# A change to a kernel

A Trainium2 kernel in raw Bass. Each change is traced through the code before it is run; then its result is given, and at the end why.

## The inputs

From the reference program:

~~~python
D_MODEL = 1024
BATCH = 1
SEQ = 512
DEPTH = 2
DEC_BATCH = 8
DEC_SEQ = 16
PAST_LEN = 256
CHUNK = 64
WINDOW = 128
WINDOW_CHUNKS = WINDOW // CHUNK
H_A = 8
KV_A = 2
G_A = H_A // KV_A
HD_A = 64
H_B = 8
Q_LORA = 384
KV_LORA = 256
NOPE_B = 64
ROPE_B = 32
HALF_B = ROPE_B // 2
V_B = 64
ROPE_THETA = 10000.0
N_BUCKETS = 32
MAX_DISTANCE = 128
D_FF = int(math.ceil(8 * D_MODEL / 3 / 256)) * 256
EPS = 1e-6
QBLOCK = 128
NEG = -1e30
SPLITS = [H_A * HD_A, KV_A * HD_A, KV_A * HD_A, Q_LORA, KV_LORA, ROPE_B, D_MODEL, D_MODEL]
D_IN = sum(SPLITS)
SPLIT_IDX = [int(i) for i in np.cumsum(SPLITS)[:-1]]
kernel_name = 'hybrid_swa_sink_mla_streaming_step'
_drawn_inputs = setup_inputs
def setup_inputs(seed: int = 0) -> dict:
    key = jax.random.key(seed)
    ks = jax.random.split(key, 24)
    def nrm(i, shape, scale):
        return jax.random.normal(ks[i], shape, jnp.float32) * scale
    wrows = min(WINDOW, PAST_LEN)
    return {
        'x_prompt': nrm(0, (BATCH, SEQ, D_MODEL), 1.0),
        'x_sample': nrm(1, (DEC_BATCH, DEC_SEQ, D_MODEL), 1.0),
        'cache_a_k': nrm(2, (DEPTH, DEC_BATCH, wrows, KV_A, HD_A), 1.0),
        'cache_a_v': nrm(3, (DEPTH, DEC_BATCH, wrows, KV_A, HD_A), 1.0),
        'cache_b_ckv': nrm(4, (DEPTH, DEC_BATCH, PAST_LEN, KV_LORA), 1.0),
        'cache_b_kpe': nrm(5, (DEPTH, DEC_BATCH, PAST_LEN, ROPE_B), 1.0),
        'rel_table': nrm(6, (N_BUCKETS, H_A), 0.5),
        'g_mix': 1.0 + nrm(7, (DEPTH, D_MODEL), 0.01),
        'w_in': nrm(8, (DEPTH, D_MODEL, D_IN), D_MODEL ** -0.5),
        'sink_a': nrm(9, (DEPTH, H_A), 0.5),
        'g_cq': 1.0 + nrm(10, (DEPTH, Q_LORA), 0.01),
        'w_uq': nrm(11, (DEPTH, Q_LORA, H_B * (NOPE_B + ROPE_B)), Q_LORA ** -0.5),
        'g_ckv': 1.0 + nrm(12, (DEPTH, KV_LORA), 0.01),
        'w_ukv': nrm(13, (DEPTH, KV_LORA, H_B * (NOPE_B + V_B)), KV_LORA ** -0.5),
        'w_oa': nrm(14, (DEPTH, H_A * HD_A, D_MODEL), (H_A * HD_A) ** -0.5),
        'w_ob': nrm(15, (DEPTH, H_B * V_B, D_MODEL), (H_B * V_B) ** -0.5),
        'w_out': nrm(16, (DEPTH, D_MODEL, D_MODEL), D_MODEL ** -0.5),
        'g_ffn': 1.0 + nrm(17, (DEPTH, D_MODEL), 0.01),
        'w_gate': nrm(18, (DEPTH, D_MODEL, D_FF), D_MODEL ** -0.5),
        'w_up': nrm(19, (DEPTH, D_MODEL, D_FF), D_MODEL ** -0.5),
        'w_down': nrm(20, (DEPTH, D_FF, D_MODEL), D_FF ** -0.5),
        'g_final': 1.0 + nrm(21, (D_MODEL,), 0.01),
    }
def setup_inputs(seed=0):
    import zlib
    import numpy as np
    out = dict(_drawn_inputs(seed))
    spreads = {}
    factors = {'g_mix': 5.52,
     'sink_a': 64.0,
     'g_cq': 8.0,
     'g_ckv': 5.74,
     'g_ffn': 5.419,
     'g_final': 30.078}
    for name, (base, spread) in spreads.items():
        noise = np.random.default_rng([zlib.crc32(name.encode()), seed]).standard_normal(out[name].shape)
        drawn = base * np.exp(spread * noise) if base else spread * noise
        out[name] = __import__('jax').numpy.asarray(drawn.astype(out[name].dtype))
    for name, factor in factors.items():
        out[name] = (out[name] * factor).astype(out[name].dtype)
    return out
~~~

## The kernel

This version passes the check below. Parts that the changes do not touch are left out, as marked.

~~~python
import math
from contextlib import ExitStack
import numpy as np
import concourse.bass as bass
from concourse import mybir
F32 = mybir.dt.float32
F32R = mybir.dt.float32r
ALU = mybir.AluOpType
ACT = mybir.ActivationFunctionType
AX = mybir.AxisListType
P = 128
D_MODEL, DEPTH = 1024, 2
SEQ, DEC_BATCH, DEC_SEQ, PAST = 512, 8, 16, 256
CHUNK, WINDOW = 64, 128
KV_A, G_A, HD_A = 2, 4, 64
H_B, NOPE, ROPE, V_B = 8, 64, 32, 64
Q_LORA, KV_LORA = 384, 256
D_FF = 2816
# ... lines 19 to 22 left out
HALF = T // 2
KD = D_MODEL // P
KQ, KC = Q_LORA // P, KV_LORA // P
N_CHUNK = SEQ // CHUNK
N_QT = SEQ // P
QK_B = NOPE + ROPE
SCALE_A, SCALE_B = HD_A**-0.5, QK_B**-0.5
SEEN = PAST - (PAST // CHUNK - 1) * CHUNK
KEYS_A = SEEN + DEC_SEQ
KEYS_B = PAST + DEC_SEQ
REL = 192
FF_PASSES = [5, 4, 4, 4, 5]
FF_LEAD = 4
PAIRS = D_FF // P - FF_LEAD
KH = KD // 2
A11, S2, A12, S3, S1, A22, S4 = range(7)
N_IN = 12
GATES = 2 * KD
GATES_A = 1 + N_CHUNK // 2 + DEC_BATCH // 4
# ... lines 42 to 45 left out
UNIT_MERGE = UNIT_GB + GATES - GATES_A + 1
# ... lines 47 to 50 left out
TILE_UQ = N_IN
# ... lines 52 to 59 left out
TILES = TILE_DOWN + KD * len(FF_PASSES)
# ... lines 61 to 66 left out
CREDIT = 2
J_A, J_SA, J_B, J_SB = 0, N_CHUNK, N_CHUNK + DEC_BATCH, N_CHUNK + DEC_BATCH + N_QT * H_B
JOBS = J_SB + DEC_BATCH
O_SA, O_B = N_CHUNK, N_CHUNK + DEC_BATCH
O_SB = O_B + N_QT
# ... lines 72 to 81 stand in the diff
        return GATE_B + 5, j - J_B - 2 * H_B, 1
    if j >= J_SB:
        return GATES - 2, j - J_SB, 1
# ... lines 85 to 90 left out
    return part[0] if part and part[1] + part[2] == KD else None
def gate_unit(g, block=0):
    if g < GATES_A:
# ... lines 94 to 100 stand in the diff
def nhi_count(l, k, n):
    return l * 4 * KH + 2 * LOW_ORDER.index((k, 2 * ((n - 1) // 2))) + (n - 1) % 2 + 1
def pass_pairs(p):
# ... lines 104 to 168 left out
def build(nc, io):
    with ExitStack() as ctx:
# ... lines 171 to 179 left out
        def sem(name):
            return ctx.enter_context(nc.semaphore(name))
# ... lines 182 to 214 left out
        vwin = at("vwin", [P, N_CHUNK, P], F32, B0 + 24 * T)
# ... lines 216 to 226 left out
        va_c = at("va_c", [KEYS_A, DEC_BATCH, P], F32, D0 + 2048)
# ... lines 228 to 238 left out
        pT = at("pT", [P, 2, 512], F32, H0 + 4096)
# ... lines 240 to 297 left out
        acc = ctx.enter_context(nc.psum_tensor("acc", [P, 2, 2, 512], F32))
        psS = ctx.enter_context(nc.psum_tensor("psS", [P, 2, 512], F32))
        psU = ctx.enter_context(nc.psum_tensor("psU", [P, 2, 512], F32))
        psT, psO = psU[:, 0, :], psU[:, 1, :]
        bank = [psS[:, 0, :], psS[:, 1, :], psT, psO]
# ... lines 303 to 314 left out
        acc_full, s_evac = sem("acc_full"), sem("evacuated")
# ... lines 316 to 330 left out
        s_scored, s_maxed, s_exped, s_probs = sem("scored"), sem("maxed"), sem("exped"), sem("probs_ready")
        s_turned, s_pT, s_pv, s_o = sem("probs_turned"), sem("pT_copied"), sem("pv_done"), sem("o_copied")
# ... lines 333 to 350 left out
        s_p1, s_u2, s_u3, s_c22, s_last_two = sem("p1_copied"), sem("u2_ready"), sem("u3_ready"), sem("c22_ready"), sem("c21_c12_ready")
        s_silu_a, s_silu_b, s_times, s_ahi = sem("silu_first"), sem("silu_second"), sem("act_times"), sem("act_hi_ready")
        dve_chain = sem("dve_chain")
# ... lines 354 to 360 stand in the diff
            return acc[:, m % 2, :, 0:HALF]
        def rows_of(t, k, n):
            return t[k % 2][:, 2 * n:2 * n + 2, :]
# ... lines 364 to 369 left out
        def wait_alone(engine, sem_, value):
            engine.wait_ge(sem_, value)
            engine.sem_inc(waits_counted, 1)
        block = ctx.enter_context(nc.Block())
        @block.sync
        def _(sp):
# ... lines 376 to 404 left out
            sp.dma_start(io["rel_rows"].rearrange("h (q r) -> h q r", r=REL),
                         rel_row[:, :].unsqueeze(1).to_broadcast([8, CHUNK, REL])).then_inc(rel_stored, 16)
            load(AHEAD_RAW, AHEAD_RAW % 2)
            sp.wait_ge(rel_stored, 16)
            for h in range(8):
                bands = io["rel_rows"][h, CHUNK - 1:CHUNK - 1 + CHUNK * (REL - 1)].rearrange("(q r) -> q r", r=REL - 1)
                hh = h % 2
                sp.dma_start(bias_p[hh * CHUNK:(hh + 1) * CHUNK, h // 2, :], bands[:, 0:WINDOW]).then_inc(bias_loaded, 16)
                sp.dma_start(bias_s[h * DEC_SEQ:(h + 1) * DEC_SEQ, :], bands[0:DEC_SEQ, 0:KEYS_A]).then_inc(bias_loaded, 16)
            for l in range(DEPTH):
                for n in range(AHEAD_RAW + (1 if l == 0 else 0), AHEAD_RAW + 4):
                    load(l * UNITS + n, n % 2)
                sp.wait_ge(s_evac, l * TILES + (CREDIT + 1))
                sp.dma_start(ka_c[:, :, :], io["ka_c"][l]).then_inc(acache_loaded, 16)
                sp.dma_start(va_c[0:SEEN, :, :], io["va_c"][l]).then_inc(acache_loaded, 16)
# ... lines 420 to 423 left out
                def store_gate(g):
                    sp.wait_ge(s_sig, l * GATES + (g + 1))
                    sp.dma_start(io["gates"][l * GATES + g], gate[:, g % 2, :]).then_inc(gates_stored[g % 2], 16)
                for n in range(N_IN + 2, UNIT_UQ + 3):
# ... lines 428 to 430 left out
                    if n == N_IN + 6:
                        wait_alone(sp, s_kpe, l + 1)
                        sp.wait_ge(s_evac, l * TILES + (CREDIT + N_IN))
# ... lines 434 to 454 left out
                sp.wait_ge(s_evac, l * TILES + (CREDIT + TILE_MERGE))
# ... lines 456 to 460 left out
                for b in range(DEC_BATCH):
                    s = b % 4
                    if b >= 4:
                        sp.wait_ge(s_scored, l * JOBS + (J_SB + b - 3))
                    sp.dma_start(cb_t[:, s, :, 0:PAST], io["cb_t"][l * DEC_BATCH + b]).then_inc(bcache_loaded[s], 16)
                    sp.dma_start(cb_p[0:ROPE, s, 0:PAST], io["cb_p"][l * DEC_BATCH + b]).then_inc(bcache_loaded[s], 16)
                    if b == 0 or b >= 4:
                        sp.wait_ge(s_pv, l * JOBS + (J_SB + b - 3 if b else J_SB))
# ... lines 469 to 477 left out
                def gates_back(c):
# ... lines 479 to 482 left out
                    for q in range(2):
                        sp.wait_ge(gates_stored[q], l * (8 * GATES) + 16 * (c + 1))
                        sp.dma_start(tmp[2 * (c % 2) + q][:, :], io["gates"][l * GATES + (2 * c + q)]).then_inc(gates_in[c % 2], 16)
# ... lines 486 to 525 left out
        def _(pool):
# ... lines 527 to 544 left out
            def sums(l, i):
# ... lines 546 to 548 left out
                src = raw[raw_of(i)]
# ... lines 550 to 576 left out
        def _(act):
            sqr, sqt = Signal(s_sq, 5 + 2 * KD, KD), Signal(s_sqrt, 4)
            def high(l, k, i=None, each=0, cols=KD * P, tiles_done=None):
                slot, pair = k % 2, k // 2
                loaded = l * (16 * UNITS // 2) + 16 * (pair + 1)
                used = l * UNITS + k
                if i is not None:
                    loaded, used = loaded + i * (8 * each), used + i * each
                act.wait_ge(w_loaded[slot], loaded)
                if tiles_done is None:
                    act.wait_ge(w_started, used)
                else:
                    act.wait_ge(acc_full, l * TILES + tiles_done)
                act.activation(w_hi[:, slot, 0:cols], w_raw[:, slot, 0:cols], ACT.Copy).then_inc(s_w_hi, 1)
# ... lines 591 to 636 left out
            def lead_root(l):
# ... lines 638 to 642 left out
                act.activation(two(rstd[:, :]), psS[:, :, 0:HALF], ACT.Copy).then_inc(s_lead_copied, 1)
                high(l, UNIT_FF + 2)
            def lead_silu(l, t):
                act.wait_ge(s_evac, l * TILES + (CREDIT + TILE_FF + 2 * t + 1))
                act.activation(half_p1[0][:, :], half_p1[0][:, :], ACT.Silu).then_inc(s_silu, 1)
            def lead_high(l, t):
                act.wait_ge(s_evac, l * TILES + (CREDIT + TILE_FF + 2 * t + 2))
# ... lines 650 to 741 left out
            def exps(l, j, parts, width, src, with_sink):
                act.wait_ge(s_maxed, l * JOBS + (j + 1))
                s = j % 2
                for i in range(parts):
                    last = act.activation(width(probs, s, i), src(i), ACT.Exp, bias=nm[:, s, i:i + 1],
# ... lines 747 to 750 left out
            def turn(l, j, pieces):
                act.wait_ge(s_turned, l * JOBS + (j + 1))
# ... lines 753 to 760 stand in the diff
                    lo = CHUNK if j == 0 else 0
                    part = lambda t, s, i: free3(t[:, s, :])[:, i, lo:]
                    exps(l, j, 4, part, lambda i: part(probs, j % 2, i), True)
                else:
                    part = lambda t, s, i: t[:, s, 0:KEYS_A]
                    exps(l, j, 1, part, lambda i: probs[:, j % 2, 0:KEYS_A], True)
            def turn_a(l, j):
                rows = CHUNK if j == 0 else P
                turn(l, j, [(rows, slice(0, 512))] if j < J_SA else [(KEYS_A, slice(0, P))])
            def out_a(l, j):
# ... lines 771 to 781 stand in the diff
                exps(l, j, 1, lambda t, s, i: t[:, s, 0:nk], lambda i: score_bank(j)[:, 0:nk], False)
            def turn_b(l, j):
                if j < J_SB:
                    turn(l, j, [(P, slice(0, ((j - J_B) // H_B + 1) * P))])
                else:
                    turn(l, j, [(P, slice(0, PAST)), (DEC_SEQ, slice(PAST, PAST + P))])
            def out_b(l, j):
                if j < J_SB:
                    t, h = divmod(j - J_B, H_B)
                    if h == H_B - 1:
                        out_copy(l, j, obT[:, :, t * P:(t + 1) * P], free3(psO))
                else:
                    b = j - J_SB
                    out_copy(l, j, o_lat[:, :, :, b * DEC_SEQ:(b + 1) * DEC_SEQ],
                             psO[:, 0:KC * P].rearrange("p (a h q) -> p a h q", a=KC, q=DEC_SEQ))
# ... lines 797 to 802 stand in the diff
                    if j + 1 < last:
                        exp(l, j + 1)
                    if j == first and lead == GATE_B:
                        high(l, gate_unit(lead) + 1)
                    turn(l, j)
                    if j == first:
                        sigmoid(l, lead)
                    else:
                        out(l, j - 1)
                        if gate_ended(j - 1) is not None:
                            sigmoid(l, gate_ended(j - 1))
                    if gate_started(j) is not None:
                        high(l, gate_unit(gate_started(j)) + 1)
                out(l, last - 1)
                if gate_ended(last - 1) is not None:
                    sigmoid(l, gate_ended(last - 1))
            for l in range(DEPTH):
                sqr.layer(l)
                sqt.layer(l)
                for m in range(N_IN):
                    if m == 0:
                        act.wait_ge(acc_full, l * TILES + 1)
                        high(l, AHEAD_HI)
                        for j in range(2):
                            act.wait_ge(acc_full, l * TILES + (j + 1))
                            act.activation(two(cq_raw[:, j, :]), acc2(j), ACT.Copy).then_inc(s_evac, 1)
                        root(l, 0, psS, rstd, D_MODEL, 1 + AHEAD_HI)
                    elif m == 1:
                        act.wait_ge(s_cq_scaled, l * 2 + 1)
                        sqr.fire(act.activation(sum_c[:, :], cq_raw[:, 0, :], ACT.Square))
                    elif m in (2, 3):
                        if m == 2:
                            act.wait_ge(s_cq_scaled, l * 2 + 2)
                        else:
                            act.wait_ge(s_evac, l * TILES + (CREDIT + m))
                        sqr.fire(act.activation(sq[:, (m - 1) % 2, :], cq_raw[:, m - 1, :], ACT.Square))
                    elif m == 4:
                        act.wait_ge(stat_done, l * 4 + 2)
                    if m in (4, 5):
                        act.wait_ge(s_evac, l * TILES + (CREDIT + m))
# ... lines 843 to 845 left out
                    if 1 < m < N_IN - 1:
                        high(l, m + AHEAD_HI)
                    if m == 4:
                        root(l, 1, psS, rstd_q, Q_LORA)
                for r in range(4):
                    act.wait_ge(s_vprep, l * 4 + (r + 1))
                    if r < 2:
                        act.activation(vwin[:, 4 * r:4 * r + 4, :], free3(bank[r]), ACT.Copy).then_inc(s_vprep_c, 1)
                    else:
# ... lines 855 to 861 stand in the diff
                        high(l, UNIT_UQ + u + 1)
                    if t >= 2:
                        act.wait_ge(acc_full, l * TILES + (TILE_UQ + t + 1))
                        act.activation(two(qB[0:NOPE, 2 * (t - 2) + 1, :]), acc2(t)[NOPE:P], ACT.Copy,
                                       scale=SCALE_B).then_inc(s_nope, 1)
                high(l, UNIT_UKV + 1)
                for c in range(H_B // 2):
                    act.wait_ge(acc_full, l * TILES + (TILE_UK + c + 1))
                    act.activation(kB[0:NOPE, 2 * c + 1, :], acc[NOPE:P, c % 2, 0, :], ACT.Copy).then_inc(s_kcopy, 1)
                high(l, UNIT_GB)
                jobs(l, J_B, J_SB, exp_b, turn_b, out_b, GATE_B)
                high(l, gate_unit(GATE_SB) + 1)
                for r in range(8):
                    if r == 4:
                        high(l, gate_unit(GATE_SB) + 2)
# ... lines 877 to 890 left out
                act.activation(obT[:, :, SEQ:T], free3(psS[:, 0, :]), ACT.Copy).then_inc(s_obs_c, 1)
# ... lines 892 to 899 left out
                act.wait_ge(gates_stored[0], l * (8 * GATES) + 8 * GATES)
                act.wait_ge(gates_stored[1], l * (8 * GATES) + 8 * GATES)
                for c in range(KD):
                    high(l, UNIT_OUT + c + AHEAD_HI)
                    act.wait_ge(s_evac, l * TILES + (CREDIT + TILE_OUT + c + 1))
# ... lines 905 to 914 left out
                if True:
                    if l == DEPTH - 1:
# ... lines 917 to 919 left out
                        for c in range(KD):
                            if c < KD - 2:
                                high(l, unit + c + 2, cols=n_k * P)
                            for n, (t0, t1) in enumerate([(0, T)] if c < KD - 1 else [(0, CUT), (CUT, T)]):
                                if c < KD - 1:
                                    act.wait_ge(s_evac, l * TILES + (CREDIT + tile + c + 1))
# ... lines 926 to 934 left out
                    else:
                        for c in range(KD):
                            high(l, unit + c + 2, cols=(n if c < KD - 2 else KD) * P)
                            act.wait_ge(s_evac, l * TILES + (CREDIT + tile + c + 1))
# ... lines 939 to 952 left out
            def copy_spread(part):
                t0, t1 = RANGES[part]
                act.wait_ge(s_spread_again, part + 1)
                act.activation(rstd[:, t0:t1], acc[:, 0, part, 0:t1 - t0], ACT.Copy).then_inc(spread_copied, 1)
# ... lines 957 to 965 left out
        def _(pe):
            def unit_ready(n):
                pe.wait_ge(s_w_lo, n + 1)
            def tile_free(m):
                pe.wait_ge(s_evac, m + 1)
            def reduce_sum(src, dst):
                for half in range(2):
                    last = pe.matmul(dst[:, half, 0:HALF], ones[:, :], src[:, half * HALF:(half + 1) * HALF],
                                     start=True, stop=True)
                last.then_inc(stat_done, 1)
            def bias_table():
                pe.wait_ge(table_loaded, 32)
                pe.matmul(psU[0:8, 0, 0:REL], table[:, :], onehot[:, :], start=True, stop=True).then_inc(rel_done, 1)
# ... lines 979 to 988 stand in the diff
                        r = slice(g * HD_A, (g + 1) * HD_A)
                        for pp in range(2):
                            q = qA[r, (2 * c + pp) * P:(2 * c + pp + 1) * P]
                            k0, k1 = (0, CHUNK) if c == 0 else ((c - 1) * CHUNK, (c + 1) * CHUNK)
                            col = pp * P
                            last = pe.matmul(window_bank(s, g)[:, col + P - (k1 - k0):col + P], q, kT[r, k0:k1],
                                             start=True, stop=True, skip_group_check=True)
                else:
                    b = j - J_SA
                    t0 = SEQ + b * DEC_SEQ
                    for g in range(KV_A):
                        r = slice(g * HD_A, (g + 1) * HD_A)
                        q = qA[r, 4 * t0:4 * (t0 + DEC_SEQ)]
                        pe.matmul(psS[r, s, 0:SEEN], q, ka_c[r, b, :], start=True, stop=True, skip_group_check=True)
                        last = pe.matmul(psS[r, s, SEEN:KEYS_A], q, kT[r, t0:t0 + DEC_SEQ], start=True, stop=True,
                                         skip_group_check=True)
                last.then_inc(s_scored, 1)
            def turn_a(l, j):
                if j == 0:
                    wait_alone(pe, s_probs, l * JOBS + (j + 1))
                else:
                    pe.wait_ge(s_probs, l * JOBS + (j + 1))
                    pe.wait_ge(s_pT, l * JOBS + j)
                s = j % 2
                if j < J_SA:
                    lo = CHUNK if j == 0 else 0
                    for i in range(4):
                        last = pe.transpose(psT[0:P - lo, i * P:(i + 1) * P], probs[:, s, i * P + lo:(i + 1) * P], ident[:, :])
                else:
                    last = pe.transpose(psT[0:KEYS_A, 0:P], probs[:, s, 0:KEYS_A], ident[:, :])
# ... lines 1019 to 1035 stand in the diff
                if j == J_B + 2:
                    pe.wait_ge(s_evac, l * TILES + (CREDIT + TILE_MERGE))
                if j - 4 >= (J_SB if j >= J_SB else J_B):
                    pe.wait_ge(s_exped, l * JOBS + (j - 3))
                if j < J_SB:
                    t, h = divmod(j - J_B, H_B)
# ... lines 1042 to 1053 left out
                last.then_inc(s_scored, 1)
            def turn_b(l, j):
                pe.wait_ge(s_probs, l * JOBS + (j + 1))
                if j >= 1:
                    pe.wait_ge(s_pT, l * JOBS + j)
                s = j % 2
                n = (j - J_B) // H_B + 1 if j < J_SB else KC
# ... lines 1061 to 1065 left out
            def pv_heads(l, j):
                t, h = divmod(j - J_B, H_B)
                pe.wait_ge(s_pT, l * JOBS + (j + 2))
                if h == 0:
                    pe.wait_ge(s_o, l * O_GROUPS + (O_B + t))
                for i in range(t + 1):
                    for s in range(2):
                        r = slice(s * V_B, (s + 1) * V_B)
                        last = pe.matmul(psO[r, (h // 2) * P:(h // 2 + 1) * P], vB[:, i, (h + s) * V_B:(h + s + 1) * V_B],
                                         pT[:, s, i * P:(i + 1) * P], start=i == 0, stop=i == t, skip_group_check=True)
                        if i == t:
                            last.then_inc(s_pv, 1)
            def pv_b(l, j):
                pe.wait_ge(s_pT, l * JOBS + (j + 1))
# ... lines 1080 to 1082 left out
                if b > 0:
                    pe.wait_ge(s_o, l * O_GROUPS + (O_SB + b))
                for a in range(KC):
                    out = psO[:, a * P:(a + 1) * P]
                    for i in range(KC):
                        pe.matmul(out, cb_v[:, b % 4, i, a * P:(a + 1) * P], pT[:, s, i * P:(i + 1) * P],
                                  start=i == 0, stop=False, skip_group_check=True)
                    last = pe.matmul(out, cvn[:, b, a * P:(a + 1) * P], pT[:, s, PAST:PAST + P],
                                     start=False, stop=True, skip_group_check=True)
# ... lines 1092 to 1098 stand in the diff
                    new = k == 0 or gate_unit(g, k) != gate_unit(g, k - 1)
                    if new:
                        unit_ready(l * UNITS + gate_unit(g, k))
                    whi, wlo = w_hi[:, slot, k * P:(k + 1) * P], w_lo[:, slot, k * P:(k + 1) * P]
                    for w, x, s0, s1 in ((whi, h_hi, k == 0, False), (whi, h_lo, False, False), (wlo, h_hi, False, k == KD - 1)):
                        for half in range(2):
                            last = pe.matmul(acc[:, gate_acc(g), half, 0:HALF], w, x[:, k, half * HALF:(half + 1) * HALF],
                                             start=s0, stop=s1)
                            if new:
                                last.then_inc(w_started, 1)
# ... lines 1109 to 1114 stand in the diff
                gate_blocks(l, lead, blocks)
                if first == J_SB:
                    pe.wait_ge(s_sprep_c, l * 8 + 8)
                turn(l, first)
                for j in range(first, last):
                    if j + ahead < last:
                        score(l, j + ahead)
                    g, k, n = gate_part(j) or (0, 0, 0)
                    before = (n + 1) // 2 if k else 0
                    if before:
                        gate_blocks(l, g, range(k, k + before))
                    pv(l, j)
                    if n > before:
                        gate_blocks(l, g, range(k + before, k + n))
                    if j + 1 < last:
                        turn(l, j + 1)
            def head_jobs(l):
                for j in range(J_B, J_B + 4):
                    score_b(l, j)
                gate_blocks(l, GATE_B, range(KD))
                turn_b(l, J_B)
                for j in range(J_B, J_SB, 2):
# ... lines 1137 to 1226 left out
            def passes(m, slot, blocks, starts, last_wait=None, between=None):
# ... lines 1228 to 1242 left out
            def down(l, p):
                unit, tile_ = UNIT_DOWN + KD * p, TILE_DOWN + KD * p
                seen = l * (D_FF // P) + sum(FF_PASSES[:p + 1])
                wait_alone(pe, s_act, seen - 1)
# ... lines 1247 to 1252 left out
            def two_tiles(l, unit, tile_, n_k, seen, early):
                for s, blocks in ((0, range(n_k - 1)), (1, range(early)), (0, range(n_k - 1, n_k)), (1, range(early, n_k))):
# ... lines 1255 to 1257 left out
                    elif s == 0:
                        pe.wait_ge(s_act, seen)
# ... lines 1260 to 1271 left out
            def product(l, i, o):
# ... lines 1273 to 1281 left out
                if o == A11 and i == 0:
                    pe.wait_ge(s_evac, l * TILES + (CREDIT + TILE_DOWN - 1))
# ... lines 1284 to 1286 left out
                elif o == A11 and now >= 2:
                    pe.wait_ge(s_silu_a, now - 1)
                    pe.wait_ge(s_last_two, now - 1)
                    if y == 0:
                        pe.wait_ge(s_evac, l * TILES + (CREDIT + TILE_DOWN + KD * sum(1 for j in range(i) if turn_of(j) is not None)))
                elif o == S1 and i == 0:
                    pe.wait_ge(s_evac, l * TILES + (CREDIT + TILE_DOWN))
# ... lines 1294 to 1307 left out
            def last_tiles(l, unit, tile_, n_k):
# ... lines 1309 to 1315 left out
                for part, (t0, t1) in enumerate([(0, CUT), (CUT, T)]):
                    for k in range(n_k):
                        whi, wlo = w_hi[:, s, k * P:(k + 1) * P], w_lo[:, s, k * P:(k + 1) * P]
                        for w, x, s0, s1 in ((whi, act_hi, k == 0, False), (whi, act_lo, False, False),
                                             (wlo, act_hi, False, k == n_k - 1)):
                            last = pe.matmul(acc[:, (tile_ + 1) % 2, part, 0:t1 - t0], w, x[:, k, t0:t1], start=s0, stop=s1)
                    last.then_inc(s_part, 1)
            for l in range(DEPTH):
                T0 = l * TILES
# ... lines 1325 to 1333 left out
                pe.wait_ge(s_evac, T0 + (CREDIT + KQ + KC + 3))
                pe.wait_ge(s_sqrt, l * 4 + 3)
                pe.wait_ge(const_loaded, 16 * 8)
                for r in range(4):
                    for i in range(4):
                        if r < 2:
                            c = 4 * r + i
                            t0 = max(c - 1, 0) * CHUNK
                            last = pe.transpose(bank[r][:, i * P:(i + 1) * P], vT[:, t0:t0 + P], ident[:, :])
                        else:
# ... lines 1344 to 1355 stand in the diff
                        pe.wait_ge(s_gate_evac, l * GATES + (GATES_A - 1 + t))
                    if first == 0:
                        unit_ready(l * UNITS + (UNIT_UQ + u))
                    tile_free(T0 + (TILE_UQ + t))
# ... lines 1360 to 1366 left out
                for c in range(H_B // 2):
                    m = TILE_UK + c
                    tile_free(T0 + m)
# ... lines 1370 to 1373 left out
                    for k in range(KC):
                        b = c * KC + k
                        whi, wlo = w_hi[:, ks, b * P:(b + 1) * P], w_lo[:, ks, b * P:(b + 1) * P]
                        for w, x, s0, s1 in ((whi, c_hi, k == 0, False), (whi, c_lo, False, False), (wlo, c_hi, False, k == KC - 1)):
                            last = pe.matmul(acc[:, m % 2, 0, :], w, x[:, k, :], start=s0, stop=s1)
# ... lines 1379 to 1400 left out
                pe.wait_ge(s_o, l * O_GROUPS + O_SB)
# ... lines 1402 to 1422 left out
                pe.wait_ge(s_o, l * O_GROUPS + O_GROUPS)
# ... lines 1424 to 1431 left out
                wait_alone(pe, s_gate_evac, l * GATES + (GATES - 1))
                with pe.Fori(0, KD // 2) as i:
                    for cc in range(2):
                        unit_ready(l * UNITS + i * 2 + (UNIT_MERGE + cc))
                        for br in range(2):
                            pe.wait_ge(s_osplit, l * 8 + (4 * br + 4))
                            if br == 1:
                                pe.wait_ge(s_gate_evac, l * GATES + GATES)
# ... lines 1440 to 1477 left out
        def _(dve):
# ... lines 1479 to 1514 left out
            for n in range(CREDIT):
                dve.memset(nm[:, 0, n:n + 1], 0.0).then_inc(s_evac, 1)
                dve.wait_ge(s_evac, n + 1)
# ... lines 1518 to 1550 left out
                then(s, dve.tensor_tensor(total[:, :], total[:, :], sq[:, i % 2, :], ALU.add))
            def after(v):
                dve.wait_ge(dve_chain, v)
# ... lines 1554 to 1560 stand in the diff
                            q = slice(2 * g, 2 * g + 2)
                            scored = chain.fire(dve.scalar_tensor_tensor(
                                v[:, q], free3(window_bank(s, g)[:, 0:2 * P])[:, :, lo:], SCALE_A, bias_p[:, q, lo:],
                                ALU.mult, ALU.add))
                    else:
                        n, v, sink = 1, probs[:, s, 0:KEYS_A], sink_s[:, l, :]
                        scored = chain.fire(dve.scalar_tensor_tensor(v, psS[:, s, 0:KEYS_A], SCALE_A, bias_s[:, :],
                                                                     ALU.mult, ALU.add))
                if b is not None:
                    sb, nb = b % 2, 4 if b < J_SA else 1
                    dve.wait_ge(s_exped, l * JOBS + (b + 1))
                    summed = chain.fire(dve.tensor_tensor(rd[:, sb, 0:nb], den[:, sb, 0:nb], se[:, sb, 0:nb], ALU.add))
                if a is not None:
                    after(scored)
                    maxed = chain.fire(dve.tensor_reduce(nm[:, s, 0:n], v, AX.X, ALU.max, negate=True))
                if b is not None:
                    after(summed)
                    inverted = chain.fire(dve.reciprocal(rd[:, sb, 0:nb], rd[:, sb, 0:nb]))
                if a is not None:
                    after(maxed)
                    least = chain.fire(dve.scalar_tensor_tensor(nm[:, s, 0:n], sink, -1.0, nm[:, s, 0:n], ALU.mult, ALU.min))
                if b is not None:
                    after(inverted)
                    if nb == 4:
                        lo = CHUNK if b == 0 else 0
                        v = free3(probs[:, sb, :])[:, :, lo:]
                        prb.fire(dve.tensor_tensor(v, v, rd[:, sb, :].unsqueeze(2).to_broadcast([P, 4, P - lo]), ALU.mult))
                    else:
                        v = probs[:, sb, 0:KEYS_A]
                        prb.fire(dve.tensor_scalar(v, v, rd[:, sb, 0:1], None, ALU.mult))
                if a is not None:
                    after(least)
                    mxd.fire(dve.tensor_tensor(sd[:, s, 0:n], sink, nm[:, s, 0:n], ALU.add))
            def lat_step(l, a, b):
                def keys(j):
                    return KEYS_B if j >= J_SB else ((j - J_B) // H_B + 1) * P
                if a is not None:
                    if J_SB <= a < JOBS - 3:
                        new_columns(l, a + 3 - J_SB)
                    dve.wait_ge(s_scored, l * JOBS + (a + 1))
                    if a < J_SB:
                        hidden = chain.fire(dve.memset(score_bank(a)[0:CHUNK, keys(a) - CHUNK:keys(a)], NEG))
                if b is not None:
                    sb = b % 2
                    dve.wait_ge(s_exped, l * JOBS + (b + 1))
# ... lines 1606 to 1614 left out
            def new_columns(l, b):
                s, t0 = b % 4, SEQ + b * DEC_SEQ
                if b >= 4:
                    dve.wait_ge(s_scored, l * JOBS + (J_SB + b - 3))
                then(chain, dve.tensor_copy(cb_t[:, s, :, PAST:KEYS_B], ckvT[:, :, t0:t0 + DEC_SEQ]))
                then(newc, dve.tensor_copy(cb_p[0:ROPE, s, PAST:KEYS_B], kpeT[NOPE:QK_B, t0:t0 + DEC_SEQ]))
            def gate_out(l, g):
                dve.wait_ge(gate_full, l * GATES + (g + 1))
# ... lines 1623 to 1628 stand in the diff
                    step(l, j + 1 if j + 1 < last else None, j)
                    if j == first:
                        gate_out(l, lead)
                    elif gate_ended(j - 1) is not None:
                        gate_out(l, gate_ended(j - 1))
                if gate_ended(last - 1) is not None:
                    gate_out(l, gate_ended(last - 1))
# ... lines 1636 to 1686 left out
            def mix_rows(l, k):
                n, src, dst = (l * KH + k) * 3, rows[k % 2], mixed[k % 2]
# ... lines 1689 to 1691 left out
                dve.tensor_tensor(dst[:, :, :].rearrange("p (a b) t -> p b a t", b=2)[:, 0],
                                  src[:, :, :].rearrange("p (a b) t -> p b a t", b=2)[:, 1], src[:, 0:2, :], ALU.subtract).then_inc(s_mixed, 1)
                dve.wait_ge(s_mixed, n + 1)
                dve.tensor_tensor(dst[:, 1, :], src[:, 3, :], dst[:, 0, :], ALU.subtract).then_inc(s_mixed, 1)
                dve.wait_ge(s_mixed, n + 2)
                dve.tensor_tensor(dst[:, 3, :], src[:, 2, :], dst[:, 1, :], ALU.subtract).then_inc(s_mixed, 1)
# ... lines 1698 to 1826 left out
            for l in range(DEPTH):
# ... lines 1828 to 1831 left out
                for j in range(2):
                    dve.wait_ge(s_evac, l * TILES + (CREDIT + j + 1))
# ... lines 1834 to 1855 left out
                for i, dst in enumerate([kT, vT]):
                    m = KQ + KC + 1 + i
                    fill(l, m)
                    then(evac, dve.tensor_tensor(two(dst[:, :]), acc2(m), two(rstd[:, :]), ALU.mult))
                    if i == 0:
                        invert(l, 2, rstd_c)
                for j in range(4):
                    m = KQ + KC + 3 + j
                    fill(l, m)
                    cut = HALF // CHUNK
                    for dst, half, t0, t1, q, sg in ((qA_p[:, 0:cut, j, :], 0, 0, HALF, CHUNK, chain),
                                                     (qA_p[:, cut:, j, :], 1, 0, SEQ - HALF, CHUNK, chain),
                                                     (qA_s[:, :, j, :], 1, SEQ - HALF, HALF, DEC_SEQ, evac)):
                        then(sg, dve.tensor_tensor(
                            dst, acc[:, m % 2, half, t0:t1].rearrange("p (c q) -> p c q", q=q),
# ... lines 1871 to 1874 left out
                        split(ckvT[:, j, 0:SEQ], c_hi[:, j, :], c_lo[:, j, :], csp)
                    for k in ((), (0,), (1, 2), ())[j]:
                        then(chain, dve.scalar_tensor_tensor(cq_raw[:, k, :], cq_raw[:, k, :], g_cq[:, l, k:k + 1],
# ... lines 1878 to 1884 stand in the diff
                    then(chain, dve.scalar_tensor_tensor(two(tmp[2 * half][:, :]), acc2(m), SCALE_B, two(rope_cos[:, :]),
                                                         ALU.mult, ALU.mult))
                    then(evac, dve.scalar_tensor_tensor(two(tmp[2 * half + 1][:, :]), acc2(m), rope_sign[:, 0:1],
# ... lines 1888 to 1897 left out
                for c in range(H_B // 2):
                    m = TILE_UK + c
                    fill(l, m)
                    then(evac, dve.tensor_copy(kB[0:NOPE, 2 * c, :], acc[0:NOPE, m % 2, 0, :]))
                for t in range(N_QT):
                    m = TILE_UV + t
                    fill(l, m)
                    then(evac, dve.tensor_copy(vB[:, t, :], acc[:, m % 2, 0, :]))
                jobs(l, J_B, J_SB, lat_step, GATE_B)
# ... lines 1907 to 1911 left out
                dve.wait_ge(s_pv, l * JOBS + J_SB)
# ... lines 1913 to 1940 left out
                def residual(c, m, k_sq, g, seen=None):
# ... lines 1942 to 1948 left out
                    dve.wait_ge(s_hhi, seen)
# ... lines 1950 to 2007 left out
def _weight_units(w_in, w_uq, w_ukv, w_oa, w_ob, w_out, w_gate, w_up, w_down):
    units = np.zeros((DEPTH * UNITS, P, KD, P), np.float32)
    pairs = np.zeros((DEPTH * PAIRS, P, 2, KD, P), np.float32)
    cut = np.cumsum([0, 512, 128, 128, Q_LORA, KV_LORA, ROPE, D_MODEL, D_MODEL])
# ... lines 2012 to 2137 left out
~~~

## The check

Each version is built for the chip and then run in the instruction-level simulator with its race detector on. The run must end, and the outputs must be finite and agree with the reference within bounds. A version can fail by a data race, a semaphore race, a deadlock, NaN or inf, wrong values, a read of memory that it has not written, or a refusal by the build. The simulator fills memory that was never written with NaN and refuses most reads of bytes that still belong to an earlier tile. The race detector takes semaphore waits and drains, with what follows from them, as order. Queue order serves between TensorE's matmuls and transposes, except in the row-tile case below; on another engine it does not order a compute instruction's write after an earlier compute instruction's read, whatever the distance. It also counts as data races, when nothing orders them, two engines on one PSUM bank and 32-partition quadrant, reads included; two matmuls from different row tiles of one tiling mode into one bank and quadrant; and two Pool instructions in which different Q7 cores both read or both write the same 16 partitions, the cores being counted from each operand's start partition. A wait on an engine's compute instruction covers its earlier compute instructions. Most reads of SBUF or PSUM bytes last written under another tensor's name are refused, padding included.

## Change 1, to the kernel above

~~~diff
--- before.py
+++ after.py
@@ -72,10 +72,6 @@
 O_GROUPS = O_SB + DEC_BATCH
 assert UNITS % 2 == 0 and TILES % 2 == 0 and UNIT_MERGE % 2 == 0
 def gate_part(j):
-    if j < J_SA:
-        return 1 + j // 2, 4 * (j % 2), 4
-    if j < J_B:
-        return 1 + N_CHUNK // 2 + (j - J_SA) // 4, 2 * ((j - J_SA) % 4), 2
     if j < J_B + 2 * H_B:
         return GATE_B + 1 + (j - J_B) // 4, 2 * ((j - J_B) % 4), 2
     if j < J_B + 3 * H_B:
@@ -94,7 +90,22 @@
         return N_IN + g
     return UNIT_GB + g - GATES_A + (g > GATE_SB or (g == GATE_SB and block >= KD // 2))
 def gate_acc(g):
-    return 1 if g in (GATES_A - 1, GATES - 1) else 0
+    return (g + 1) % 2 if g < GATES_A else int(g == GATES - 1)
+def window_fill(j):
+    p = (j - J_A) // 2
+    if j < J_SA:
+        g, k, cut = 1 + p, 0, 3
+        return (g, range(k, cut)) if j % 2 == 0 else (g, range(cut, KD))
+    p -= N_CHUNK // 2
+    g, k = 1 + N_CHUNK // 2 + p // 2, 4 * (p % 2) + 2 * (j % 2)
+    return g, range(k, k + 2)
+def window_ended(p):
+    if p <= N_CHUNK // 2:
+        return p
+    return 1 + N_CHUNK // 2 if p == N_CHUNK // 2 + 2 else None
+def window_started(p):
+    g, blocks = window_fill(2 * p)
+    return g if blocks[0] == 0 else None
 LOW_ORDER = [(k, n) for k in range(KH) for n in (0, 2)]
 def nlo_count(l, k, n):
     return l * 4 * KH + 2 * LOW_ORDER.index((k, 2 * ((n - 1) // 2))) + (n - 1) % 2 + 1
@@ -354,7 +365,10 @@
         waits_counted = sem("waits_counted")
         cache_out, new_out, y_out = sem("cache_rows_out"), sem("new_rows_out"), sem("y_out")
         def window_bank(s, g):
-            return psS[:, g, :] if s == 0 else acc[:, 1, g, :]
+            return psS[:, g, s * 2 * P:(s + 1) * 2 * P]
+        def window_out(j):
+            n = 4 * (CHUNK if j < J_SA else DEC_SEQ)
+            return slice(j % 2 * 2 * P, j % 2 * 2 * P + n)
         def score_bank(j):
             return psS[:, j % 2, :] if j % 4 < 2 else acc[:, 1, j % 2, :]
         def acc2(m):
@@ -753,8 +767,8 @@
                 for rows, cols in pieces:
                     last = act.activation(pT[0:rows, j % 2, cols], psT[0:rows, cols], ACT.Copy)
                 last.then_inc(s_pT, 1)
-            def out_copy(l, j, dst, src):
-                act.wait_ge(s_pv, l * JOBS + (j + 1))
+            def out_copy(l, j, dst, src, seen=None):
+                act.wait_ge(s_pv, l * JOBS + (j + 1 if seen is None else seen))
                 act.activation(dst, src, ACT.Copy).then_inc(s_o, 1)
             def exp_a(l, j):
                 if j < J_SA:
@@ -771,11 +785,11 @@
                 if j < J_SA:
                     c = j
                     out_copy(l, j, oaT[:, :, c * CHUNK:(c + 1) * CHUNK],
-                             psO[:, 0:4 * CHUNK].rearrange("p (j q) -> p j q", q=CHUNK))
+                             psO[:, window_out(j)].rearrange("p (j q) -> p j q", q=CHUNK), j // 2 * 2 + 2)
                 else:
                     t0 = SEQ + (j - J_SA) * DEC_SEQ
                     out_copy(l, j, oaT[:, :, t0:t0 + DEC_SEQ],
-                             psO[:, 0:4 * DEC_SEQ].rearrange("p (j q) -> p j q", q=DEC_SEQ))
+                             psO[:, window_out(j)].rearrange("p (j q) -> p j q", q=DEC_SEQ), j // 2 * 2 + 2)
             def exp_b(l, j):
                 s = j % 2
                 nk = KEYS_B if j >= J_SB else ((j - J_B) // H_B + 1) * P
@@ -797,6 +811,19 @@
             def sigmoid(l, g):
                 act.wait_ge(s_gate_evac, l * GATES + (g + 1))
                 act.activation(gate[:, g % 2, :], gate[:, g % 2, :], ACT.Tanh, scale=0.5).then_inc(s_sig, 1)
+            def window_jobs(l):
+                for p in range(J_B // 2):
+                    exp_a(l, 2 * p)
+                    exp_a(l, 2 * p + 1)
+                    turn_a(l, 2 * p)
+                    if window_ended(p) is not None:
+                        sigmoid(l, window_ended(p))
+                    if window_started(p) is not None:
+                        high(l, gate_unit(window_started(p)) + 1)
+                    turn_a(l, 2 * p + 1)
+                    out_a(l, 2 * p)
+                    out_a(l, 2 * p + 1)
+                sigmoid(l, GATES_A - 1)
             def jobs(l, first, last, exp, turn, out, lead):
                 exp(l, first)
                 for j in range(first, last):
@@ -855,7 +882,7 @@
                         act.activation(va_c[SEEN:KEYS_A, 4 * (r - 2):4 * (r - 1), :], free3(bank[r])[0:DEC_SEQ],
                                        ACT.Copy).then_inc(s_vprep_c, 1)
                 high(l, N_IN + 1)
-                jobs(l, J_A, J_B, exp_a, turn_a, out_a, 0)
+                window_jobs(l)
                 act.wait_ge(new_out, l * 64 + 64)
                 for t, (u, block_) in enumerate(UQ_AT):
                     if block_ == 0:
@@ -979,10 +1006,8 @@
             pe.wait_ge(consts_made, 2)
             def score_a(l, j):
                 s = j % 2
-                if j >= J_SA:
-                    wait_alone(pe, s_maxed, l * JOBS + (j - 1))
-                elif j >= 2:
-                    pe.wait_ge(s_maxed, l * JOBS + (j - 1))
+                if j >= 2 and j % 2 == 0:
+                    wait_alone(pe, s_maxed, l * JOBS + j)
                 if j < J_SA:
                     c = j
                     for g in range(KV_A):
@@ -1019,17 +1044,17 @@
                 last.then_inc(s_turned, 1)
             def pv_a(l, j):
                 wait_alone(pe, s_pT, l * JOBS + (j + 1))
-                if j >= 1:
+                if j >= 2 and j % 2 == 0:
                     wait_alone(pe, s_o, l * O_GROUPS + j)
                 s = j % 2
                 for g in range(KV_A):
                     r = slice(g * HD_A, (g + 1) * HD_A)
                     if j < J_SA:
                         nk = CHUNK if j == 0 else P
-                        last = pe.matmul(psO[r, 0:2 * P], vwin[0:nk, j, r], pT[0:nk, s, g * 2 * P:(g + 1) * 2 * P],
+                        last = pe.matmul(psO[r, window_out(j)], vwin[0:nk, j, r], pT[0:nk, s, g * 2 * P:(g + 1) * 2 * P],
                                          start=True, stop=True, skip_group_check=True)
                     else:
-                        last = pe.matmul(psO[r, 0:CHUNK], va_c[:, j - J_SA, r], pT[0:KEYS_A, s, r],
+                        last = pe.matmul(psO[r, window_out(j)], va_c[:, j - J_SA, r], pT[0:KEYS_A, s, r],
                                          start=True, stop=True, skip_group_check=True)
                 last.then_inc(s_pv, 1)
             def score_b(l, j):
@@ -1092,7 +1117,7 @@
                 last.then_inc(s_pv, 1)
             def gate_blocks(l, g, blocks):
                 if blocks[0] == 0:
-                    if g > 0:
+                    if g > 1:
                         pe.wait_ge(s_gate_evac, l * GATES + (g if gate_acc(g) == gate_acc(g - 1) else g - 1))
                 for k in blocks:
                     slot = gate_unit(g, k) % 2
@@ -1109,6 +1134,24 @@
                                 new = False
                 if blocks[-1] == KD - 1:
                     last.then_inc(gate_full, 1)
+            def window_jobs(l):
+                score_a(l, 0)
+                score_a(l, 1)
+                gate_blocks(l, 0, range(3, KD))
+                for j in range(0, J_B, 2):
+                    turn_a(l, j)
+                    gate_blocks(l, *window_fill(j))
+                    turn_a(l, j + 1)
+                    if j + 2 < J_B:
+                        score_a(l, j + 2)
+                        score_a(l, j + 3)
+                        pv_a(l, j)
+                        pv_a(l, j + 1)
+                        gate_blocks(l, *window_fill(j + 1))
+                    else:
+                        gate_blocks(l, *window_fill(j + 1))
+                        pv_a(l, j)
+                        pv_a(l, j + 1)
             def jobs(l, first, last, score, turn, pv, ahead, lead, blocks):
                 for j in range(first, first + ahead):
                     score(l, j)
@@ -1344,12 +1387,11 @@
                             t0 = SEQ + (4 * (r - 2) + i) * DEC_SEQ
                             last = pe.transpose(bank[r][0:DEC_SEQ, i * P:(i + 1) * P], vT[:, t0:t0 + DEC_SEQ], ident[:, :])
                     last.then_inc(s_vprep, 1)
-                pe.wait_ge(s_evac, T0 + (CREDIT + N_IN - 1))
+                pe.wait_ge(s_evac, T0 + (CREDIT + N_IN))
                 gate_blocks(l, 0, range(3))
-                pe.wait_ge(s_evac, T0 + (CREDIT + N_IN))
                 pe.wait_ge(s_vprep_c, l * 4 + 4)
                 pe.wait_ge(acache_loaded, l * 32 + 32)
-                jobs(l, J_A, J_B, score_a, turn_a, pv_a, 2, 0, range(3, KD))
+                window_jobs(l)
                 pe.wait_ge(s_cq, l * KQ + KQ)
                 for t, (u, first) in enumerate(UQ_AT):
                     if t < 2:
@@ -1554,7 +1596,7 @@
             def window_step(l, a, b):
                 if a is not None:
                     s, lo = a % 2, CHUNK if a == 0 else 0
-                    dve.wait_ge(s_scored, l * JOBS + (a + 1))
+                    dve.wait_ge(s_scored, l * JOBS + (a // 2 * 2 + 2))
                     if a < J_SA:
                         n, v, sink = 4, free3(probs[:, s, :])[:, :, lo:], sink_p[:, l, :]
                         for g in range(KV_A):
@@ -1623,6 +1665,14 @@
                 if g >= 2:
                     dve.wait_ge(gates_stored[g % 2], l * (8 * GATES) + 16 * (g // 2))
                 then(gev, dve.tensor_tensor(two(gate[:, g % 2, :]), acc2(gate_acc(g)), two(rstd[:, :]), ALU.mult))
+            def window_jobs(l):
+                for p in range(J_B // 2):
+                    window_step(l, 2 * p, None)
+                    window_step(l, 2 * p + 1, 2 * p)
+                    if window_ended(p) is not None:
+                        gate_out(l, window_ended(p))
+                    window_step(l, None, 2 * p + 1)
+                gate_out(l, GATES_A - 1)
             def jobs(l, first, last, step, lead):
                 step(l, first, None)
                 for j in range(first, last):
@@ -1878,7 +1928,7 @@
                                                              rstd_q[:, :], ALU.mult, ALU.mult))
                         split(cq_raw[:, k, :], cq_hi[:, k, :], cq_lo[:, k, :], cqr)
                 dve.wait_ge(bias_loaded, 16 * 16)
-                jobs(l, J_A, J_B, window_step, 0)
+                window_jobs(l)
                 for half in range(2):
                     m = TILE_UQ + half
                     fill(l, m)
~~~

### Trace

1. Hunks in order.
- `gate_part` loses its window branches.
- `gate_acc` alternates for g < GATES_A, and `window_fill`, `window_ended` and `window_started` appear.
- `window_bank` moves from psS/acc[:,1] to halves of psS banks g. `window_out` picks a half of psO.
- ACT: `out_copy` takes `seen`, `out_a` waits for the pair, and `window_jobs` is new.
- PE: `score_a` waits on s_maxed and `pv_a` on s_o only at even j. `gate_blocks` waits for g > 1. `window_jobs` is new, and the N_IN evacuation wait moves ahead of gate 0.
- DVE: `window_step` waits for the scored pair, and `window_jobs` is new.

2. Numbers: J_SA = 8, J_B = 16, GATES_A = 1+4+2 = 7, KEYS_A = 80. `window_fill`: j=0 gives (1, 0..2), j=1 (1, 3..7), j=6 and 7 gate 4. j=8,9,10,11 give gate 5 blocks 0-1, 2-3, 4-5, 6-7, and j=12..15 give gate 6. Gate 0 gets `range(3)` and then `range(3, KD)`. Every block of seven gates is filled once, in order.

3. Gate accumulators. gate_acc is 1,0,1,0,1,0,1 for g = 0..6. Does gate 0 in acc[:,1] meet tile 11? `pe.wait_ge(s_evac, T0 + (CREDIT + N_IN))` now precedes it, and covers acc 0 for gate 1, which has no wait of its own. Gate 2 waits for s_gate_evac 1 (gate 0 out), and gate 6 waits for 5 (gate 4 out). Gate 7 differs in slot from gate 6 and waits for 6, so gate 5 has left acc 0. The UQ tiles wait for 6 and 7 gates, for acc 0 and acc 1. All slots are closed. Tile 11's last evacuation is the DVE's `qA_s` operation, which in the printed lines needs nothing from gate 0, so the earlier wait makes no cycle.

4. Score banks. Job 0 writes psS[:,0,0:256] from row tile 0 and psS[:,1,0:256] from row tile 64, and job 1 the upper halves. Each bank is fed by one row tile only. Does the DVE read job 0 while the PE writes job 1 in the same bank? `dve.wait_ge(s_scored, l * JOBS + (a // 2 * 2 + 2))` gives 2 for both. `score_a(2)` waits for s_maxed 2, so both reads are over. Job 3 has no wait, but follows job 2's on the PE. Job 8 waits for 8, which frees both banks before the sample layout (bank s, partitions split by g, so the two row tiles stay in separate quadrants). First use follows s_vprep_c 4, and job 16 follows s_gate_evac 7, fired after the last window step. For j=0 only columns 64:128 of each 128 are written, and the DVE reads from lo=64.

5. psO. Even jobs use columns 0:256 and odd ones 256:512; sample jobs use 64 columns at 0 or 256. ACT waits for s_pv = `j // 2 * 2 + 2`, so it never reads the bank while the partner is being written. `pv_a(2)` waits for s_o 2, and `pv_a(14)` for 14. Each product is one start/stop matmul, so clearing written bits of the bank loses no partial sum; the PSUM page of the Trainium skill says only bits, not data, are cleared.

6. Question: with the s_o wait gone between pv 0 and pv 1, do row tiles collide? pv 0 contracts 64 rows and pv 1 contracts 128, on the same bank and quadrants but disjoint columns. The rule concerns different row tiles of one tiling mode; a 64-row tile and the full array are different modes. Later pairs contract 128 or 80 rows, all starting at 0 in the full array. No listed conflict applies.

7. psT and pT. `turn_a(1)` waits for s_pT 1 and turn 2 for 2, so psT is drained. ACT writes pT slot 0 for job 2 after s_turned 3, which the PE signals after pv 0. That wait covers the earlier matmul.

8. probs and statistics. The DVE writes probs slot 0 for job 2 after s_scored 4; the PE issues score 2 and 3 after turns 0 and 1, so their reads are covered. Job 3 has the same value. nm slot 0 is rewritten after step(1,0) waited for s_exped 1; slot 1 after step(None,1) waited for s_exped 2. ACT's exp 2 writes den slot 0 after s_maxed 3, later than the DVE's read. rd slot 0 is rewritten after s_exped 3, which follows s_maxed 3, fired later than the DVE's product for job 0. `window_step(l, None, b)` touches no name that only the a branch sets.

9. Progress, p=0. Scores 0 and 1, then gate 0 finishes. DVE: step 0, then step(1,0) waits for exp 0, fires probs 1 and maxed 2. gate_out(0) has gate_full 1, then comes probs 2. ACT: exp 0, exp 1, turn 0, sigmoid 0, `high` of unit 14, which needs unit 13 started; the PE starts it after turn 0 and before turn 1. PE: turn 1, scores 2 and 3 on maxed 2, then both products and fill 1. ACT's outs need s_pv 2, and the PE reaches it without them.

10. Middle p=4: gate_out(4) needs gate 4, complete after fill(7). Gate 5 starts on s_gate_evac 4. p=5 ends no gate. p=6 ends gate 5, complete after fill(11). p=7: the PE fills gate 6 before products 14 and 15, and the DVE ends with gate_out(6). `window_started` yields 1,2,3,4,5 for p=0..4 and 6 for p=6, so units 14..19 get one `high` each. The ACT order of sigmoids and `high` calls matches the old one, so the SP's loads and `store_gate` keep their order; its partly hidden loop needs no new order.

11. Counts: per job one s_maxed, s_probs, s_pT, s_o and s_pv remain, so layer 1's bases hold. Shapes: each free3 view of `window_bank` has 256 columns, and the pv outputs are 256 and 64 wide, equal to their moving operands. `gate_part` is called only from job 16 on in the printed lines.

12. Weighing: no fault found. The riskiest new access is the second half-bank write to psS and psO beside a reader. It is closed by the pair values in `window_step` and `out_copy`, and by the even-j waits. The remaining doubt is how the 64-row pv 0 beside the 128-row pv 1 is judged. The forecast is a pass.

Verdict before the run: it passes the check (chance of passing: 87 in 100).

### Result

The version passed the check. It also gave the right result on a Trainium2 chip.

## Why change 1 passed

A near version failed with a data race:

~~~text
PsumBankConflict: PSUM bank conflict (core 0): DVE READ(psS) and the earlier PE WRITE(psS) both use PSUM bank 4, partitions 0-31, and nothing orders them: the earlier instruction is PE instruction #623 and engine DVE is only synchronized with PE instructions through #621.
Prior Instruction I-5651 :  PE Matmult out=[dt.float32@psS_set+384:[[1024, 128], [1, 128]]] in=[dt.float32@kT_85_set:[[640, 64], [1, 128]], dt.float32@qA_83_set+384:[[2560, 64], [1, 128]]] start_tensor_calc=True stop_tensor_calc=True tile_size=(64, 128) tile_position=(0, 0) 
[cut]
~~~

From that version to this one (the hunks that bear on the fault; 3 others are left out):

~~~diff
--- before.py
+++ after.py
@@ -1007,8 +1007,6 @@
             def score_a(l, j):
                 s = j % 2
-                if j >= J_SA:
-                    wait_alone(pe, s_maxed, l * JOBS + (j - 1))
-                elif j >= 2:
-                    pe.wait_ge(s_maxed, l * JOBS + (j - 1))
+                if j >= 2 and j % 2 == 0:
+                    wait_alone(pe, s_maxed, l * JOBS + j)
                 if j < J_SA:
                     c = j
@@ -1599,5 +1597,5 @@
                 if a is not None:
                     s, lo = a % 2, CHUNK if a == 0 else 0
-                    dve.wait_ge(s_scored, l * JOBS + (a + 1))
+                    dve.wait_ge(s_scored, l * JOBS + (a // 2 * 2 + 2))
                     if a < J_SA:
                         n, v, sink = 4, free3(probs[:, s, :])[:, :, lo:], sink_p[:, l, :]
~~~

Window jobs now come in pairs that share banks. `window_bank` puts group g of both jobs in halves of `psS[:, g, ...]`, so job 1's scores land in the banks from which DVE reads job 0. The easiest break is that read starting too soon. `dve.wait_ge(s_scored, l * JOBS + (a // 2 * 2 + 2))` makes both reads wait until the pair is written. In the other direction `wait_alone(pe, s_maxed, l * JOBS + j)` at even j keeps the next pair's writes behind both reads.

The near version waited for `a + 1`, so job 0's read needed only s_scored 1. The named write fits job 1 of the first pair: `qA_83_set+384` is c = 1, pp = 1, and `psS_set+384` is 256 + 128 in bank g = 0. Its four matmuls follow #621, so #623 is the second, while DVE is synchronised only through #621. The columns are disjoint. The deciding rule is the message's bank and quadrant test; the PSUM page of the Trainium skill agrees that disjoint columns of one bank still collide.

psO was changed in the same way: `out_a` waits for `j // 2 * 2 + 2`, and `pv_a` for s_o = j at even j. The near run stopped before showing a conflict there (not run).

The trace in hindsight. The forecast was right. Step 4 decided it: it asked whether DVE reads job 0 while PE writes job 1 in one bank, and closed it with value 2 for both, the very conflict of the near run. Step 5 did the same for psO. One statement is false: step 6 says later pairs run "in the full array". Each product writes the 64 partitions of `psO[r, ...]`, so the tile is 128 rows by 64 columns. Its conclusion stands, since those tiles all start at row 0. The pass settles for the checker the doubt about the 64-row pv 0 beside the 128-row pv 1. Step 10's remark on load order rested on left-out lines of `gate_started` and the SP loop.

To carry over. When two jobs are packed into halves of one PSUM bank, check that each read is ordered against every write by another engine in the same bank and 32-partition quadrant, the partner job's included, and that the next writers there are ordered after all those reads, whatever the columns.
